# A change to a kernel

A Trainium2 kernel in raw Bass. Each change is traced through the code before it is run; then its result is given, and at the end why.

## The inputs

From the reference program:

~~~python
D_MODEL = 1024
BATCH = 1
SEQ = 1024
DEPTH = 1
PLE_DIM = 256
D_RG = D_MODEL // 2
RG_BLOCKS = 8
RG_BLOCK = D_RG // RG_BLOCKS
CONV_WIDTH = 4
RG_C = 8.0
D_HG = D_MODEL // 2
HG_HEAD_DIM = 128
HG_HEADS = D_HG // HG_HEAD_DIM
HG_CHUNK = 64
D_MIX = D_RG + D_HG
D_IN = 2 * D_RG + 4 * D_HG
EPS = 1e-6
DEPTH_2 = 2
CHUNK = 64
Q_BLOCK = 128
N_A = DEPTH_2 // 2
N_B = DEPTH_2 - N_A
ALPHA = (2.0 * DEPTH_2) ** 0.25
BETA = (8.0 * DEPTH_2) ** -0.25
A_HEAD_DIM = 64
A_HEADS = D_MODEL // A_HEAD_DIM
LORA_W = 64
LORA_A = 64
LORA_G = 128
GN_EPS = 64e-5
B_HEAD_DIM = 64
B_HEADS = D_MODEL // (2 * B_HEAD_DIM)
SUBLN_EPS = 1e-5
REL_BUCKETS = 32
REL_MAX_DIST = 128
D_FF = 4 * D_MODEL
LN_EPS = 1e-5
_drawn_inputs = setup_inputs
def setup_inputs(seed=0):
    out = dict(first_inputs(seed))
    for name, value in second_inputs(seed + 1).items():
        if name != "x":
            out[name + "_2"] = value
    return out
def setup_inputs(seed=0):
    import zlib
    import numpy as np
    out = dict(_drawn_inputs(seed))
    spreads = {}
    factors = {'rg_ba': 8.0,
     'rg_bx': 7.06,
     'hg_lb': 8.0,
     'ple_norm_w': 3.186,
     'b_ple_gate': 3.121,
     'a_w1_2': 8.0,
     'a_w2_2': 8.0,
     'a_a0_2': 7.095,
     'a_k_k_2': 6.255,
     'a_k_a_2': 5.414,
     'a_lnx_g_2': 5.913,
     'a_lnx_b_2': 8.0,
     'b_subln_g_2': 5.21}
    for name, (base, spread) in spreads.items():
        noise = np.random.default_rng([zlib.crc32(name.encode()), seed]).standard_normal(out[name].shape)
        drawn = base * np.exp(spread * noise) if base else spread * noise
        out[name] = __import__('jax').numpy.asarray(drawn.astype(out[name].dtype))
    for name, factor in factors.items():
        out[name] = (out[name] * factor).astype(out[name].dtype)
    return out
~~~

## The kernel

This version passes the check below. Parts that the changes do not touch are left out, as marked.

~~~python
import math
from contextlib import ExitStack
import numpy as np
import concourse.bass as bass
from concourse import mybir
F32, F32R = mybir.dt.float32, mybir.dt.float32r
ALU = mybir.AluOpType
ACT = mybir.ActivationFunctionType
P = 128
T = 1024
D = 1024
KT = D // P
TT = T // P
# ... lines 14 to 17 left out
C = 64
# ... lines 19 to 24 left out
HEAD = 64
HEADS_A = D // HEAD
HEADS_B = D // (2 * HEAD)
# ... lines 28 to 30 left out
LINE = T + P
# ... lines 32 to 43 left out
PAIR = (slice(0, HEAD), slice(HEAD, P))
CONST_AT = {name: sum(n for _, n in CONSTS[:i]) for i, (name, _) in enumerate(CONSTS)}
NCONST = sum(n for _, n in CONSTS)
class Sig:
    def __init__(self, k, name, step=1):
        self.sem, self.step, self.n, self.at = k.ctx.enter_context(k.nc.semaphore(name)), step, 0, {}
        self.k = k
        k.sigs.append(self)
    def mark(self, key):
        self.n += self.step
        assert self.k.counted or key not in self.at, key
        self.at[key] = self.n
        return self.sem, self.step
    def __call__(self, key):
        return self.sem, (self.at[key] if self.k.counted else self.at.get(key, 0))
# ... lines 59 to 61 left out
        self.read = [Sig(k, f"{name}{i}_read") for i in range(len(views))]
# ... lines 63 to 76 left out
    def view(self, key):
        return self.views[self.slot[key]]
    def mark(self, key, i=0):
        return self.read[self.slot[key]].mark((key, i))
    def done(self, key):
        return self.read[self.slot[key]].sem, self.until[key]
# ... lines 83 to 86 left out
        self.do, self.past = do, {}
    def wait_ge(self, sem, value):
        if self.past.get(sem.name, 0) < value:
            self.past[sem.name] = value
            self.do.wait_ge(sem, value)
class Counting:
    def then_inc(self, sem, n):
        return self
    def wait_ge(self, sem, value):
        return self
# ... lines 97 to 100 left out
    def activation(self, *a, **k):
        return self
    def copy(self, *a, **k):
        return self
    def tensor_copy(self, *a, **k):
        return self
    def tensor_tensor(self, *a, **k):
        return self
    def tensor_scalar(self, *a, **k):
        return self
    def scalar_tensor_tensor(self, *a, **k):
        return self
# ... lines 113 to 122 left out
    def dma_start(self, *a, **k):
        return self
# ... lines 125 to 128 left out
def tiles(v, n):
    return v.rearrange("p (k n) -> p k n", n=n)
# ... lines 131 to 144 left out
    done = [0] * len(sides)
    for at in range(1, steps + 1):
# ... lines 147 to 155 left out
    steps = 1
    def tensor(self, pe):
        return iter(())
    def vector(self, ve):
        return iter(())
# ... lines 161 to 169 left out
        self.steps = sum(p.steps for p in phases)
# ... lines 171 to 173 left out
    def vector(self, ve):
        for p in self.phases:
            yield from padded(p.vector(ve), p.steps)
# ... lines 177 to 189 left out
class Core:
    def __init__(self, nc, ctx, a, out_t):
        self.nc, self.ctx, self.out_t, self.a = nc, ctx, out_t, a
        self.sigs, self.slots, self.counted = [], [], False
        def sb(name, words):
            return ctx.enter_context(nc.sbuf_tensor(name, [P, words], F32))
        self.x_t = tiles(sb("x_t", KT * T)[:, :], T)
# ... lines 197 to 205 left out
        self.own = 2 * KT * T
        w_at = 4 * KT * T
        named = {}
        def words_at(word, words, dtype=F32):
            name = f"arena_{dtype.name}_{word}_{words}"
            if name not in named:
                named[name] = nc.alloc_sbuf_tensor_at(name, [P, words], dtype, offset=arena + 4 * word)
            return named[name][:, :]
        self.words_at = words_at
# ... lines 215 to 219 left out
        self.mm = Sig(self, "matmuls")
# ... lines 221 to 225 left out
        self.weights = Weights(self, *[[words_at(w_at + i * WBLK, WBLK, dtype) for i in places]
                                       for places, dtype in ((range(4), F32), (range(4, 8), F32R), (range(4), F32R))])
        self.norm_on_scalar = Sig(self, "norm_on_scalar")
        self.norm_on_vector = Sig(self, "norm_on_vector")
        self.high, self.low_v, self.low_p = Sig(self, "parts_high"), Sig(self, "parts_low_v"), Sig(self, "parts_low_p")
# ... lines 231 to 237 left out
    def area(self, at, n, k=None):
        v = self.words_at(at, n)
        return v if k is None else tiles(v, n // k)
# ... lines 241 to 248 left out
    def dram(self, name, shape):
        return self.nc.dram_tensor(name, shape, F32, kind="Internal").ap()
class Weights:
# ... lines 252 to 254 left out
        self.high, self.low = Sig(k, "weights_high"), Sig(k, "weights_low")
        self.blocks, self.before, self.used_by = [], {}, {}
# ... lines 257 to 259 left out
    def add(self, blocks, before=()):
# ... lines 261 to 275 left out
    def fetch(self, sp, b):
        for i in self.ahead(self.fetched, b, 3):
            if i >= self.n:
                sp.wait_ge(*self.k.mm(self.used_by.get(i - self.n)))
            for over in self.before.get(i, ()):
                sp.wait_ge(*over())
            sp.do.dma_start(self.whole(i), self.blocks[i]).then_inc(*self.block_in[i % self.n].mark(i))
            self.fetched = i + 1
# ... lines 284 to 288 left out
    def lower(self, po, b):
        for i in self.ahead(self.low_up_to, b, 2):
            high, low = self.split(i)
# ... lines 292 to 294 left out
class Product:
    def __init__(self, k, name, blocks, ready, h=None, src=None, kt=KT, ntile=1, before=(), again=None, marks=1):
# ... lines 297 to 303 left out
    def done(self, n):
        return self.k.mm((self.name, self.h, n))
    def over(self):
        return self.done(self.n - 1)
    def view(self, n, h=None):
        unit = self.k.units.view(self.key(n))
        if self.h is not None:
            return unit[:, half(n % 2)]
        return unit if h is None else unit[:, half(h)]
    def mark(self, n, i=0):
        return self.k.units.mark(self.key(n), i if self.h is None else n % 2)
    def read(self, n, i=-1):
        sem, until = self.k.units.done(self.key(n))
        if self.h is None:
            return sem, until if i < 0 else until - self.marks + 1 + i
        return sem, until - (n % 2 == 0 and n < self.n - 1)
    def unit_read(self, n):
        return self.k.units.done(self.key(n))
    def block(self, n):
        return self.first + n // self.ntile
    def tensor(self, pe, n):
# ... lines 325 to 330 left out
        high, low = (tiles(part, self.ntile * P) for part in w.split(b))
# ... lines 332 to 343 left out
class Norm(Phase):
# ... lines 345 to 351 left out
    def parts(self, i):
# ... lines 353 to 402 left out
    steps = 2 + KT
# ... lines 404 to 417 left out
    def vector(self, ve):
        k, name = self.k, self.name
        rstd = k.norm_unit.view((name, "sums"))
        self.inverse(ve, rstd, EPS)
        yield
        yield
        ve.wait_ge(*k.mm((name, "spread")))
        for i in range(KT):
            out = self.x(i) if self.to_x else self.pieces[i % 2]
            if not self.to_x and i >= 2:
                ve.wait_ge(*self.part_ready(i - 2)[0])
            ve.do.scalar_tensor_tensor(out=out, in0=self.x(i), scalar=k.col(self.weight, i), in1=rstd[:, 0:HALF], op0=ALU.mult,
                                       op1=ALU.mult).then_inc(
                *(k.norm_unit.mark((name, "sums")) if i == KT - 1 else k.norm_on_vector.mark((name, "scaled", i))))
            if not self.to_x and i % 2 == 0:
                self.lower(ve, k.low_v, i, out)
            yield
# ... lines 435 to 453 left out
    steps = 1 + KT + 2 + 2 + KT
    def __init__(self, k, name, h, which, acc, work, src, acc_ready, area_free, parts_free=(), split=True):
        super().__init__(k, name, h, acc, work, area_free, parts_free)
        self.which, self.src, self.acc_ready, self.split = which, src, acc_ready, split
# ... lines 458 to 539 left out
        k, x = self.k, tiles(self.k.a["x_t"], T)
# ... lines 541 to 553 left out
    def vector(self, ve):
        ve.wait_ge(*self.k.consts("vec"))
        yield
class Collect(Phase):
    steps = KT
# ... lines 559 to 565 left out
    def vector(self, ve):
        for i in range(KT):
            self.norm.add(ve, i)
            yield
class InProj:
    def __init__(self, k):
# ... lines 572 to 577 left out
        blocks = each(k.a["w_in"])
# ... lines 579 to 587 left out
    steps = KT
    def __init__(self, proj, h):
        self.k, self.proj, self.h, self.product = proj.k, proj, h, proj.by_half[h]
# ... lines 591 to 611 left out
    steps = 4 * JT
    def __init__(self, proj):
        self.k, self.proj, self.product = proj.k, proj, proj.rest
# ... lines 615 to 651 left out
    def vector(self, ve):
        k = self.k
        for j in range(JT):
            yield
        for j in range(JT):
            ve.wait_ge(*self.product.done(JT + j))
            ve.do.tensor_copy(self.proj.f[:, j, :], self.product.view(JT + j)).then_inc(*self.product.mark(JT + j))
            yield
        yield
        for j in range(JT):
            ve.wait_ge(*k.mm(("v_turned", j)))
            ve.do.tensor_copy(self.proj.v_tok[:, :, j * P:(j + 1) * P], tiles(k.units.view(("v_turned", j)), P)).then_inc(
                *k.units.mark(("v_turned", j)))
            yield
# ... lines 666 to 675 left out
        self.on_vector, self.on_scalar = Sig(k, "small_on_vector"), Sig(k, "small_on_scalar")
# ... lines 677 to 704 left out
        ve.do.scalar_tensor_tensor(out=y, in0=poly, scalar=2.0, in1=y, op0=ALU.mult, op1=ALU.add).then_inc(*v.mark("softplus"))
# ... lines 706 to 721 left out
        ac.do.activation(self.z, self.z, ACT.Exp, scale=-1.0).then_inc(*self.on_scalar.mark("z"))
# ... lines 723 to 726 left out
        self.k, self.proj, self.small = k, proj, small
        self.gates = k.tmp.rearrange("p (w j n) -> p w j n", w=2, j=JT)
        self.gate_r, self.gate_i, self.decay, self.mult, self.conv = (k.area(i * T, T) for i in range(8, 13))
        self.on_vector, self.on_scalar = Sig(k, "rg_on_vector"), Sig(k, "rg_on_scalar")
# ... lines 731 to 817 left out
class Hgrn2:
    def __init__(self, k, proj, small):
        self.k, self.proj, self.small = k, proj, small
# ... lines 821 to 823 left out
        self.on_vector, self.on_scalar = Sig(k, "hg_on_vector"), Sig(k, "hg_on_scalar")
# ... lines 825 to 828 left out
    def tensor(self, pe):
        k, v, a = self.k, self.on_vector, self.on_scalar
        pair = lambda x, t: x[:, t * P:(t + 1) * P]
# ... lines 832 to 985 left out
        self.proj = proj
# ... lines 987 to 998 left out
    def vector(self, ve):
        ve.wait_ge(*self.proj.rest.over())
        ve.wait_ge(*self.k.reset_in("reset"))
        self.small.vector(ve)
        by_turns(self.hg.vector(ve), self.rg.vector(ve))
        yield
# ... lines 1005 to 1009 left out
class Out:
    def __init__(self, k, proj, branches):
        self.k, self.branches = k, branches
        at = k.own + KT * T
# ... lines 1014 to 1040 left out
        k, x = self.k, tiles(self.k.a["x_t"], T)
# ... lines 1042 to 1048 left out
    steps = KT
# ... lines 1050 to 1063 left out
    def vector(self, ve):
        for i in range(KT):
            if i % 3 != 2:
                self.lower(ve, self.k.low_v, i)
            yield
# ... lines 1069 to 1074 left out
    steps = KT
    def __init__(self, out, h):
        self.k, self.out, self.h, self.product, self.norm = out.k, out, h, out.out[h], out.norm[h]
# ... lines 1078 to 1085 left out
    def vector(self, ve):
        k = self.k
        for n in range(KT):
            x = self.norm.x(n)
            ve.wait_ge(*self.product.done(n))
            ve.wait_ge(*k.tile_in[self.h][n]("again"))
            ve.do.tensor_tensor(x, self.product.view(n), x, ALU.add).then_inc(*self.product.mark(n))
            if n:
                self.norm.add(ve, n - 1)
            if n == KT - 1:
                self.norm.add(ve, n)
            yield
# ... lines 1098 to 1108 left out
    steps = 2
# ... lines 1110 to 1123 left out
    def vector(self, ve):
        k, out = self.k, self.out
        for i in range(2):
            ve.wait_ge(*k.high(("p", i)))
            ve.do.tensor_tensor(out.p_parts[1][:, i, :], tiles(out.p_raw, T)[:, i, :], out.p_parts[0][:, i, :],
                                ALU.subtract).then_inc(*k.low_v.mark(("p", i)))
            yield
class Ple(Phase):
    steps = KT
    def __init__(self, out):
        self.k, self.out, self.product = out.k, out, out.ple_product
# ... lines 1135 to 1153 left out
    steps = KT
    def __init__(self, out, h):
        self.k, self.out, self.h, self.product, self.norm = out.k, out, h, out.gate_product[h], out.final[h]
# ... lines 1157 to 1183 left out
    def vector(self, ve):
        k, h = self.k, self.h
        for n in range(KT):
            ve.wait_ge(*self.product.read(n))
            ve.wait_ge(*self.out.ple_product.read(n))
            ve.do.tensor_tensor(self.piece(n), self.piece(n), self.out.ple[:, n, half(h)], ALU.mult).then_inc(
                *self.out.gated.mark((h, n)))
            ve.wait_ge(*self.out.gated((h, n)))
            ve.do.tensor_tensor(self.norm.x(n), self.norm.x(n), self.piece(n), ALU.add).then_inc(*self.out.added.mark((h, n)))
            if n:
                self.norm.add(ve, n - 1)
            if n == KT - 1:
                self.norm.add(ve, n)
            yield
# ... lines 1198 to 1201 left out
class MixProj:
    NAMES = ("r", "k", "a", "w", "v", "g")
    MIX = {"r": 0, "w": 1, "k": 2, "v": 3, "a": 4, "g": 5}
    def __init__(self, k, out):
        self.k, self.out = k, out
        a, own = k.a, k.own
# ... lines 1208 to 1218 left out
        self.on_scalar, self.on_vector = Sig(k, "mix_on_scalar"), Sig(k, "mix_on_vector")
# ... lines 1220 to 1223 left out
        self.place = {key: i for i, key in enumerate(self.order)}
        self.parts, self.products = {}, {}
        before = [out.gate_product[h].over for h in range(2)]
        for m in ("r", "k", "v", "g"):
            for h in range(2):
                parts = self.parts[m, h] = MixParts(self, m, h, before[h])
# ... lines 1230 to 1280 left out
        ve.do.scalar_tensor_tensor(out=dst[:, first:], in0=k.x_t[:, j, h * HALF + first - 1:last - 1],
                                   scalar=k.col("a_mu_2", self.MIX[m] * KT + j), in1=dst[:, first:], op0=ALU.mult,
                                   op1=ALU.add).then_inc(*self.on_vector.mark(("mixed", m, h, j)))
# ... lines 1284 to 1286 left out
    def vector(self, ve):
        mix = self.mix
        ve.do.tensor_scalar(mix.rest, mix.k.cols("a_mu_2", 6 * KT), -1.0, 1.0, ALU.mult, ALU.add).then_inc(
            *mix.on_vector.mark("rest"))
        yield
# ... lines 1292 to 1294 left out
        for dst, src in ((mix.lora_in, "lora_in"), (mix.lora_out, "lora_out")):
# ... lines 1296 to 1306 left out
    steps = KT + 1
# ... lines 1308 to 1336 left out
    def vector(self, ve):
        for j in range(KT + 1):
            if j < KT:
                self.mix.shifted_part(ve, self.m, self.h, j, self.piece(j))
            if j and (j - 1) % 3 != 2:
                self.lower(ve, j - 1)
            yield
# ... lines 1344 to 1349 left out
    steps = KT
# ... lines 1351 to 1357 left out
    def vector(self, ve):
        for j in range(KT):
            self.mix.shifted_part(ve, self.m, self.h, j, self.mix.plain[:, j, half(self.h)])
            yield
class MixHalf(Phase):
    steps = KT
    def __init__(self, mix, m, h):
        self.k, self.mix, self.m, self.h, self.product = mix.k, mix, m, h, mix.products[m, h]
# ... lines 1366 to 1388 left out
    def vector(self, ve):
        for n in range(KT):
            if n % 2:
                ve.do.tensor_copy(*self.evacuate(ve, n)).then_inc(*self.product.mark(n))
            yield
# ... lines 1394 to 1398 left out
class LowIn(Phase):
    steps = 2
    def __init__(self, mix, m):
        self.k, self.mix, self.m, self.rows = mix.k, mix, m, LOW_ROWS[m]
# ... lines 1403 to 1406 left out
    def tensor(self, pe):
        k, m, rows, mix = self.k, self.m, self.rows, self.mix
# ... lines 1409 to 1418 left out
    def scalar(self, ac):
        k, m, rows = self.k, self.m, self.rows
# ... lines 1421 to 1427 left out
class LowOut(Phase):
    steps = KT
    def __init__(self, mix, m):
        self.k, self.mix, self.m, self.rows = mix.k, mix, m, LOW_ROWS[m]
    def tensor(self, pe):
        k, m, rows, mix = self.k, self.m, self.rows, self.mix
# ... lines 1434 to 1452 left out
    def vector(self, ve):
        k, mix = self.k, self.mix
        for n in range(KT if self.m == "w" else 0):
            ve.wait_ge(*k.units.done((self.m, n)))
            for h in range(2):
                dst, _ = mix.staged((self.m, h, n))
                ve.do.tensor_scalar(dst, dst, -math.exp(-0.5), None, ALU.mult).then_inc(*mix.on_vector.mark(("w", h, n)))
            yield
# ... lines 1461 to 1467 left out
    steps = 2
# ... lines 1469 to 1488 left out
    def vector(self, ve):
        k, mix = self.k, self.mix
        for h in range(2):
            ve.wait_ge(*k.high(("g_hidden", h)))
            ve.do.tensor_tensor(mix.g_hidden[1][:, 0, half(h)], mix.parts["g", h].piece(0), mix.g_hidden[0][:, 0, half(h)],
                                ALU.subtract).then_inc(*k.low_v.mark(("g_hidden", h)))
            yield
# ... lines 1496 to 1498 left out
class Recurrence(Phase):
    def __init__(self, k, proj):
        self.k, self.proj = k, proj
# ... lines 1502 to 1535 left out
    def block(self, v, j, c):
        return v[:, (j * 2 + c) * P:(j * 2 + c + 1) * P]
# ... lines 1538 to 1541 left out
    def sync(self, sp):
        k, flat = self.k, lambda name, t: self.proj.scratch[name][t].rearrange("p j c -> p (j c)")
# ... lines 1544 to 1618 left out
        ve.do.tensor_tensor(w_, ec_, w_, ALU.subtract).then_inc(*ew.mark(("before", t)))
# ... lines 1620 to 1631 left out
        ve.do.scalar_tensor_tensor(out=t_, in0=a_, scalar=1.0, in1=k_, op0=ALU.subtract, op1=ALU.mult).then_inc(*ew.mark(("k0", t)))
# ... lines 1633 to 1640 left out
        ve.do.scalar_tensor_tensor(out=ar4[:, :, 0, :], in0=chunks(kk_), scalar=-1.0, in1=chunks(w_), op0=ALU.mult,
                                   op1=ALU.mult).then_inc(*ew.mark(("ar_a", t)))
# ... lines 1643 to 1682 left out
        ac.do.activation(self.en_, self.ec_, ACT.Exp, scale=-1.0).then_inc(*ea.mark(("e0", t)))
# ... lines 1684 to 1696 left out
    def scores_pe(self, pe, t):
# ... lines 1698 to 1700 left out
        for c in range(2):
            for h in range(2):
                for s in range(2):
                    bank, rows = main.take(("scores", t, c, h, s)), self.both[s]
# ... lines 1705 to 1858 left out
    def chain_pe(self, pe, t):
        k, ar = self.k, self.ar[t % 2]
        head = lambda v, h: v[:, h * C:(h + 1) * C]
        place = lambda bank, h: bank[self.both[h % 2], h // 2 * C:(h // 2 + 1) * C]
        for c in range(2):
            n, rows = self.chunk(t, c), self.both[c]
# ... lines 1865 to 1906 left out
        for i, rows in enumerate(self.both):
            ac.do.copy(out[:, i], tiles(bank[rows, :], C)).then_inc(*self.chain_s.mark((name, t, c) if i else (name, t, c, 0)))
    def chain_ac(self, ac, t):
        k = self.k
        for c in range(2):
            n, rows = self.chunk(t, c), self.both[c]
# ... lines 1913 to 1993 left out
    def finish_ac(self, ac, t):
# ... lines 1995 to 2005 left out
        for h in range(2):
# ... lines 2007 to 2009 left out
            for i in range(4):
                j = 4 * h + i
                ac.do.activation(self.f2[:, j * P:(j + 1) * P], self.side.view(("y_turned", t, h))[:, i * P:(i + 1) * P], ACT.Identity,
                                 scale=k.col("a_lnx_g_2", j), bias=k.col("a_lnx_b_2", j)).then_inc(
# ... lines 2014 to 2046 left out
    def vector(self, ve):
        ve.wait_ge(*self.proj.over())
        ve.do.memset(self.state, 0.0).then_inc(*self.chain_v.mark("cleared"))
        self.run(ve, self.elementwise_ve, self.scores_ve, self.inverse_ve, self.chain_ve, self.finish_ve)
        yield
# ... lines 2052 to 2069 left out
        self.on_vector = Sig(k, f"{name}_on_vector")
        self.parts = [BranchParts(self, h) for h in range(2)]
        self.product = [Product(k, name, each(w), self.parts[h].ready, h, before=() if h else over) for h in range(2)]
# ... lines 2073 to 2091 left out
    steps = KT
# ... lines 2093 to 2111 left out
    def vector(self, ve):
        for i in range(KT):
            if i % 3 != 2:
                self.lower(ve, self.k.low_v, i)
            yield
# ... lines 2117 to 2122 left out
    steps = KT
    def __init__(self, add, h):
        self.k, self.add, self.h, self.product = add.k, add, h, add.product[h]
# ... lines 2126 to 2133 left out
    def vector(self, ve):
        k, add, h, acc = self.k, self.add, self.h, self.add.acc[:, half(self.h)]
        for n in range(KT):
            res = add.res[:, n, half(h)]
            ve.wait_ge(*self.product.done(n))
            ve.wait_ge(*k.tile_in[h][n](add.name))
            ve.do.scalar_tensor_tensor(out=res, in0=res, scalar=ALPHA, in1=self.product.view(n), op0=ALU.mult,
                                       op1=ALU.add).then_inc(*self.product.mark(n))
            ve.wait_ge(*self.product.read(n))
            if n:
                ve.wait_ge(*add.on_vector(("sum", h, n - 1)))
                ve.do.tensor_tensor(acc, acc, res, ALU.add).then_inc(*add.on_vector.mark(("sum", h, n)))
            else:
                ve.do.tensor_copy(acc, res).then_inc(*add.on_vector.mark(("sum", h, n)))
            yield
# ... lines 2149 to 2156 left out
class Mlp:
    def __init__(self, k, layer, earlier, split):
# ... lines 2159 to 2163 left out
        self.on_vector = Sig(k, f"{self.name}_on_vector")
        self.up, self.down = {}, {}
        for g in range(groups):
            for h in range(2) if g == 0 else [None]:
                self.up[g, h] = Product(k, (self.name, "up", g), each(a["w_up"][layer, g]), earlier[h or 0].part_ready, h, marks=2)
            for h in range(2) if g == self.last else [None]:
                self.down[g, h] = Product(k, (self.name, "down", g), each(a["w_down"][layer, g]), self.hidden_ready(g, h), h,
                                          src=self.hidden)
# ... lines 2172 to 2181 left out
class Up(Phase):
    steps = KT
    def __init__(self, mlp, g, h):
        self.k, self.mlp, self.g, self.product = mlp.k, mlp, g, mlp.up[g, h]
# ... lines 2186 to 2212 left out
    def vector(self, ve):
        k, mlp, g = self.k, self.mlp, self.g
        for n in range(KT):
            for i, h in enumerate(self.product.halves):
                ve.wait_ge(*self.product.read(n, i))
                ve.do.tensor_tensor(k.tmp[:, half(h)], k.tmp[:, half(h)], k.tmp[:, half(h)], ALU.mult).then_inc(
                    *mlp.on_vector.mark(("square", g, n, h)))
            for h in self.product.halves:
                ve.wait_ge(*k.high((mlp.name, g, n, h)))
                ve.do.tensor_tensor(mlp.hidden[1][:, n, half(h)], k.tmp[:, half(h)], mlp.hidden[0][:, n, half(h)],
                                    ALU.subtract).then_inc(*k.low_v.mark((mlp.name, g, n, h)))
            yield
# ... lines 2225 to 2228 left out
class Down(Phase):
    steps = KT
    def __init__(self, mlp, g, h):
        self.k, self.mlp, self.g, self.h, self.product = mlp.k, mlp, g, h, mlp.down[g, h]
# ... lines 2233 to 2244 left out
    def vector(self, ve):
        k, mlp, h = self.k, self.mlp, self.h
        cols = slice(0, T) if h is None else half(h)
        for n in range(KT):
# ... lines 2249 to 2257 left out
            if h is not None:
                ve.wait_ge(*self.product.read(n))
# ... lines 2260 to 2270 left out
class AttnProj:
    def __init__(self, k, earlier):
# ... lines 2273 to 2277 left out
        self.v = Product(k, ("v", "attn"), w_kv[KT:], both_ready)
        self.q = Product(k, ("q", "attn"), each(a["w_q"]), both_ready)
        self.residual = k.dram("residual_attn", [P, KT * T])
        self.q_t = k.x_t
        self.k_parts = tiles(k.words_at(k.own, HEADS_A * T, F32R), T)
# ... lines 2283 to 2288 stand in the diff
                       (Values(self), []), (Queries(self), [])]
    def key_parts(self, n, s, h):
        keys = self.k_parts[:, 2 * n + s, half(h)]
        return keys[PAIR[s]], keys[PAIR[1 - s]]
class SpillResidual(Phase):
    def __init__(self, proj, h):
        self.proj, self.h = proj, h
    def sync(self, sp):
        proj, hs = self.proj, half(self.h)
        sp.wait_ge(*proj.earlier[self.h].x_ready(KT - 1))
        sp.do.dma_start(tiles(proj.residual, T)[:, :, hs], proj.k.x_t[:, :, hs]).then_inc(*proj.spilled[self.h].mark("x"))
        yield
class Keys(Phase):
    steps = KT
    def __init__(self, proj, h):
        self.k, self.proj, self.h, self.product = proj.k, proj, h, proj.keys[h]
    def sync(self, sp):
        for n in range(KT):
            self.k.weights.fetch(sp, self.product.block(n))
# ... lines 2308 to 2312 left out
    def scalar(self, ac):
        proj, h = self.proj, self.h
        for n in range(KT):
            self.k.weights.cast(ac, self.product.block(n))
            ac.wait_ge(*self.product.done(n))
            for s in range(2):
                ac.do.copy(proj.key_parts(n, s, h)[0], self.product.view(n)[PAIR[s]]).then_inc(*proj.key_high.mark((h, n, s)))
            yield
    def vector(self, ve):
        proj, h = self.proj, self.h
        for n in range(KT):
            for s in range(2):
                high, low = proj.key_parts(n, s, h)
                ve.wait_ge(*proj.key_high((h, n, s)))
                ve.do.tensor_tensor(low, self.product.view(n)[PAIR[s]], high, ALU.subtract).then_inc(
                    *(self.product.mark(n) if s else proj.key_low.mark((h, n))))
            yield
# ... lines 2330 to 2333 left out
class Values(Phase):
# ... lines 2335 to 2337 left out
    def sync(self, sp):
        k, proj = self.k, self.proj
        for n in range(KT + 1):
            if n < KT:
                k.weights.fetch(sp, self.product.block(n))
            if n:
                sp.wait_ge(*k.units.done(("v_turned", "attn", n - 1)))
                sp.do.dma_start(proj.v_store[n - 1], k.x_t[:, n - 1, :]).then_inc(*proj.v_stored[(n - 1) % 2].mark(n - 1))
            yield
    def turn(self, pe, j):
        k, key = self.k, ("v_turned", "attn", j)
        out = k.units.take(key)
        pe.wait_ge(*self.product.read(j))
# ... lines 2351 to 2361 left out
    def scalar(self, ac):
        k = self.k
        for n in range(KT):
# ... lines 2365 to 2368 left out
            ac.do.copy(self.proj.buffers[n % 2], self.product.view(n)).then_inc(*self.product.mark(n))
            yield
    def vector(self, ve):
        k = self.k
        yield
        for j in range(KT):
            key = ("v_turned", "attn", j)
            ve.wait_ge(*k.mm(key))
            for spilled in self.proj.spilled:
                ve.wait_ge(*spilled("x"))
            ve.do.tensor_copy(tiles(k.x_t[:, j, :], P), tiles(k.units.view(key), P)).then_inc(*k.units.mark(key))
            yield
    def gpsimd(self, po):
        for n in range(KT):
# ... lines 2383 to 2406 stand in the diff
            self.k.weights.lower(po, self.product.block(n))
            yield
class Heads(Phase):
# ... lines 2410 to 2416 stand in the diff
        self.lines = k.dram("bias_lines", [HEADS_B, P, LINE])
# ... lines 2418 to 2431 stand in the diff
        return (b + 1) * P
    def at(self, h, b):
        return h * TT + b
    def before(self, h, b, by):
        i = self.at(h, b) - by
        return self.blocks[i] if i >= 0 else None
    def run(self, *stages):
        for i in range(len(self.blocks) + len(stages) - 1):
            for late, stage in enumerate(stages):
                if 0 <= i - late < len(self.blocks):
                    stage(*self.blocks[i - late])
    def sync(self, sp):
        k = self.k
        sp.wait_ge(*self.proj.q.over())
        for dst, src in ((self.one_hot, k.a["one_hot"]), (self.rel, k.a["rel_bias"]),
                         (self.lam, k.a["lam"].broadcast_to([P, 4 * HEAD]))):
            sp.do.dma_start(dst, src).then_inc(*self.bias_in.mark(src.tensor.name))
# ... lines 2449 to 2469 stand in the diff
        for h in range(HEADS_B):
            for i in range(3):
                unit = k.units.take(("line", h, i))
                pe.wait_ge(*k.units.free(("line", h, i)))
                pe.do.matmul(unit[:, 0:third], self.rel[:, h:h + 1].broadcast_to([BUCKETS, P]),
# ... lines 2475 to 2480 left out
                 lambda h, b: self.weigh_pe(pe, h, b), lambda h, b: self.give_back_pe(pe, h, b))
        yield
    def scores_pe(self, pe, h, b):
        k, n, q = self.k, self.n(b), self.q[(self.at(h, b) // 2) % 2]
# ... lines 2485 to 2493 stand in the diff
                    done = pe.do.matmul(unit[:, c0:min(c0 + HALF, n)], q[:, s, w, at],
                                        self.proj.k_parts[:, 2 * h + s, c0:min(c0 + HALF, n)], start=w == 1, stop=w == 0,
                                        skip_group_check=True)
            done.then_inc(*k.mm.mark(("scored", h, b, s)))
    def turn_pe(self, pe, h, b):
        k, row = self.k, self.rows[self.at(h, b) % 3][0]
# ... lines 2500 to 2505 left out
    def weigh_pe(self, pe, h, b):
        k, attn = self.k, self.turned[self.at(h, b) % 2]
        bank = self.out.take((h, b))
        pe.wait_ge(*self.turn_unit.done((h, b)))
        pe.wait_ge(*self.v_in[h % 2](h))
# ... lines 2511 to 2514 left out
        done.then_inc(*k.mm.mark(("weighed", h, b)))
# ... lines 2516 to 2525 left out
    def scalar(self, ac):
        k, third = self.k, LINE // 3
        for h in range(HEADS_B):
            for i in range(3):
                ac.wait_ge(*k.mm(("line", h, i)))
                if h >= 2:
                    ac.wait_ge(*self.line_stored[h % 2](h - 2))
                ac.do.copy(self.lines_sb[h % 2][:, i * third:(i + 1) * third], k.units.view(("line", h, i))[:, 0:third]).then_inc(
                    *k.units.mark(("line", h, i)))
        ac.wait_ge(*self.on_vector("dots"))
        ac.do.activation(self.dots, self.dots, ACT.Exp).then_inc(*self.on_scalar.mark("dots"))
# ... lines 2537 to 2560 stand in the diff
            row = rows[s][:, 0:self.n(b)]
            ac.do.activation(row, row, ACT.Exp, bias=st[:, 2 + s:3 + s], accum_out=st[:, 4 + s:5 + s]).then_inc(
                *self.on_scalar.mark(("exp", h, b, s)))
    def turn_ac(self, ac, h, b):
        k, i, n = self.k, self.at(h, b), self.n(b)
        ac.wait_ge(*k.mm(("turned", h, b)))
        if i >= 2:
            ac.wait_ge(*k.mm(("weighed", *self.before(h, b, 2))))
        ac.do.copy(self.turned[i % 2][:, 0:n], self.turn_unit.view((h, b))[:, 0:n]).then_inc(*self.turn_unit.mark((h, b)))
    def weigh_ac(self, ac, h, b):
        k, at = self.k, slice(b * P, (b + 1) * P)
# ... lines 2572 to 2574 left out
        ac.do.activation(k.tmp[:, at], self.o[h % 2][:, at], ACT.Square, accum_out=self.sums[:, b:b + 1]).then_inc(
            *self.on_scalar.mark(("square", h, b)))
        if b == TT - 1:
            ac.wait_ge(*self.on_vector(("inverse", h)))
            ac.do.activation(self.rstd, self.rstd, ACT.Sqrt).then_inc(*self.on_scalar.mark(("root", h)))
    def vector(self, ve):
        k, lam, v = self.k, self.lam, self.on_vector
        ve.wait_ge(*self.bias_in(k.a["lam"].tensor.name))
        for i in range(2):
            ve.do.tensor_tensor(lam[:, i * HEAD:(i + 1) * HEAD], lam[:, 2 * i * HEAD:(2 * i + 1) * HEAD],
                                lam[:, (2 * i + 1) * HEAD:(2 * i + 2) * HEAD], ALU.mult).then_inc(*v.mark(("lam", i)))
            ve.wait_ge(*v(("lam", i)))
        ve.do.reduce_sum(self.dots, tiles(lam[:, 0:2 * HEAD], HEAD), mybir.AxisListType.X).then_inc(*v.mark("dots"))
        ve.wait_ge(*self.on_scalar("dots"))
        ve.do.tensor_tensor(self.nlam, self.dots[:, 1:2], self.dots[:, 0:1], ALU.subtract).then_inc(*v.mark("nlam0"))
        ve.wait_ge(*v("nlam0"))
        ve.do.tensor_scalar(self.nlam, self.nlam, -LAMBDA_INIT, None, ALU.add).then_inc(*v.mark("nlam"))
        ve.wait_ge(*self.line_stored[0](HEADS_B - 2))
        ve.wait_ge(*self.line_stored[1](HEADS_B - 1))
# ... lines 2594 to 2596 left out
    def scores_ve(self, ve, h, b):
        k, v, i, n = self.k, self.on_vector, self.at(h, b), self.n(b)
        st, rows, bias = self.stat[i % 4], self.rows[i % 3], self.bias[h % 2]
        ve.wait_ge(*self.window_in[h % 2](h))
        ve.wait_ge(*self.on_pool(("bias", h)))
# ... lines 2602 to 2605 left out
        for s in range(2):
            ve.wait_ge(*k.mm(("scored", h, b, s)))
# ... lines 2608 to 2610 left out
        for s in range(2):
            ve.wait_ge(*self.score.done((h, b, s)))
        ve.do.tensor_scalar(st[:, 2:4], st[:, 0:2], -1.0, None, ALU.mult).then_inc(*v.mark(("ntop", h, b)))
    def combine_ve(self, ve, h, b):
        v, i, n = self.on_vector, self.at(h, b), self.n(b)
        st, rows = self.stat[i % 4], self.rows[i % 3]
        inv, ratio, total = st[:, 0:2], st[:, 6:7], st[:, 4:6]
        ve.wait_ge(*self.on_scalar(("exp", h, b, 1)))
        ve.do.reciprocal(inv, total).then_inc(*v.mark(("inv", h, b)))
        ve.wait_ge(*v(("inv", h, b)))
        ve.do.scalar_tensor_tensor(out=ratio, in0=inv[:, 1:2], scalar=self.nlam, in1=total[:, 0:1], op0=ALU.mult,
                                   op1=ALU.mult).then_inc(*v.mark(("ratio", h, b)))
        ve.wait_ge(*v(("ratio", h, b)))
        ve.do.scalar_tensor_tensor(out=rows[0][:, 0:n], in0=rows[1][:, 0:n], scalar=ratio, in1=rows[0][:, 0:n], op0=ALU.mult,
                                   op1=ALU.add).then_inc(*v.mark(("combined", h, b)))
    def weigh_ve(self, ve, h, b):
        k, v, st = self.k, self.on_vector, self.stat[self.at(h, b) % 4]
        ve.wait_ge(*k.mm(("weighed", h, b)))
# ... lines 2629 to 2632 left out
        if b == TT - 1:
            ve.wait_ge(*self.on_scalar(("square", h, b)))
            if h:
                ve.wait_ge(*v(("normed", h - 1)))
            ve.do.tensor_scalar(self.rstd, self.sums, 1.0 / (2 * HEAD), SUBLN_EPS, ALU.mult, ALU.add).then_inc(
                *v.mark(("variance", h)))
            ve.wait_ge(*v(("variance", h)))
            ve.do.reciprocal(self.rstd, self.rstd).then_inc(*v.mark(("inverse", h)))
    def give_back_ve(self, ve, h, b):
        if b < TT - 1:
            return
        k, v, o = self.k, self.on_vector, self.o[h % 2]
# ... lines 2645 to 2673 stand in the diff
    steps = LayerNorm.steps
    def __init__(self, k, norm, h):
        self.k, self.norm, self.h = k, norm, h
    def sync(self, sp):
        k, hs = self.k, half(self.h)
        for i in range(KT):
            sp.wait_ge(*self.norm.x_ready(i))
            sp.do.dma_start(k.out_t[:, i, hs], k.x_t[:, i, hs]).then_inc(*k.tile_in[self.h][i].mark("out"))
# ... lines 2682 to 2690 left out
def phases_of(k):
# ... lines 2692 to 2698 left out
    mix_out = AddBranch(k, "mix_out", 0, a["w_o"], k.x_t, lambda i: wkv.y_ready(TT - 1), mix.residual, mix.spilled, wkv_over)
# ... lines 2700 to 2702 left out
    heads_over = [lambda: heads.o_ready(HEADS_B - 1)]
    attn_out = AddBranch(k, "attn_out", 2, a["w_bo"], attn.q_t, heads.o_ready, attn.residual, attn.spilled, heads_over)
# ... lines 2705 to 2715 left out
        def vector(ve):
            for phase, beside in phases:
                weave(phase.vector(ve), phase.steps, [(p.vector(ve), p.steps) for p in beside])
# ... lines 2719 to 2736 left out
def shape_constants():
    i, j = np.arange(P)[:, None], np.arange(P)[None, :]
    strict, upto = (i % C) < (j % C), (i % C) <= (j % C)
    parts = {
# ... lines 2741 to 2806 left out
~~~

## The check

Each version is built for the chip and then run in the instruction-level simulator with its race detector on. The run must end, and the outputs must be finite and agree with the reference within bounds. A version can fail by a data race, a semaphore race, a deadlock, NaN or inf, wrong values, a read of memory that it has not written, or a refusal by the build. The simulator fills memory that was never written with NaN and refuses most reads of bytes that still belong to an earlier tile. The race detector takes semaphore waits and drains, with what follows from them, as order. Queue order serves between TensorE's matmuls and transposes, except in the row-tile case below; on another engine it does not order a compute instruction's write after an earlier compute instruction's read, whatever the distance. It also counts as data races, when nothing orders them, two engines on one PSUM bank and 32-partition quadrant, reads included; two matmuls from different row tiles of one tiling mode into one bank and quadrant; and two Pool instructions in which different Q7 cores both read or both write the same 16 partitions, the cores being counted from each operand's start partition. A wait on an engine's compute instruction covers its earlier compute instructions. Most reads of SBUF or PSUM bytes last written under another tensor's name are refused, padding included.

## Change 1, to the kernel above

~~~diff
--- before.py
+++ after.py
@@ -2283,6 +2283,9 @@
         self.v_store = k.dram("v", [HEADS_B, P, T])
         self.buffers = [k.tmp, k.reset]
         self.spilled = [Sig(k, f"spilled_attn_{h}", 16) for h in ("a", "b")]
+        self.q_store = k.dram("queries", [HEADS_B, P, 4 * T])
+        self.q_stored = [Sig(k, f"q{i}_stored", 16) for i in range(2)]
+        self.query_high, self.query_low = Sig(k, "query_high"), Sig(k, "query_low")
         self.v_stored = [Sig(k, f"v{i}_stored", 16) for i in range(2)]
         self.key_high, self.key_low = Sig(k, "key_high"), Sig(k, "key_low")
         self.phases = [(Keys(self, 0), [Chain(earlier[1], SpillResidual(self, 1)), SpillResidual(self, 0)]), (Keys(self, 1), []),
@@ -2383,24 +2386,53 @@
             self.k.weights.lower(po, self.product.block(n))
             yield
 class Queries(Phase):
-    steps = KT
+    steps = KT + 1
     def __init__(self, proj):
         self.k, self.proj, self.product = proj.k, proj, proj.q
+        flat = proj.k.x_t.rearrange("p j n -> p (j n)").bitcast(F32R)
+        self.parts = [flat[:, i * 4 * T:(i + 1) * 4 * T].rearrange("p (b s w n) -> p b s w n", s=2, w=2, n=2 * P) for i in range(2)]
+    def place(self, n, s, w, rows):
+        return self.parts[n % 2][rows, :, s, w, :]
+    def drawn(self, n, s):
+        return tiles(self.product.view(n)[PAIR[s]], 2 * P)
     def sync(self, sp):
-        for n in range(KT):
-            self.k.weights.fetch(sp, self.product.block(n))
+        k, proj = self.k, self.proj
+        for n in range(KT + 1):
+            if n < KT:
+                k.weights.fetch(sp, self.product.block(n))
+            if n:
+                sp.wait_ge(*self.product.read(n - 1))
+                sp.do.dma_start(tiles(proj.q_store[n - 1], T), k.x_t[:, (n - 1) % 2 * 4:(n - 1) % 2 * 4 + 4, :]).then_inc(
+                    *proj.q_stored[(n - 1) % 2].mark(n - 1))
             yield
     def tensor(self, pe):
         for n in range(KT):
             self.product.tensor(pe, n)
             yield
     def scalar(self, ac):
+        proj = self.proj
         for n in range(KT):
             self.k.weights.cast(ac, self.product.block(n))
             ac.wait_ge(*self.product.done(n))
-            ac.wait_ge(*self.proj.v_stored[n % 2](n))
-            ac.do.activation(self.proj.q_t[:, n, :], self.product.view(n), ACT.Copy, scale=HEAD ** -0.5).then_inc(
-                *self.product.mark(n))
+            for j in range(4 * n, 4 * n + 4) if n < 2 else ():
+                ac.wait_ge(*proj.v_stored[j % 2](j))
+            if n >= 2:
+                ac.wait_ge(*proj.q_stored[n % 2](n - 2))
+            for s in range(2):
+                for w in range(2):
+                    ac.do.activation(self.place(n, s, w, PAIR[s if w == 0 else 1 - s]), self.drawn(n, s), ACT.Copy,
+                                     scale=HEAD ** -0.5).then_inc(*proj.query_high.mark((n, s, w)))
+            yield
+    def vector(self, ve):
+        proj = self.proj
+        for n in range(KT):
+            for s in range(2):
+                high = self.place(n, s, 0, PAIR[s])
+                ve.wait_ge(*proj.query_high((n, s, 1)))
+                for w in range(2):
+                    ve.do.scalar_tensor_tensor(out=self.place(n, s, w, PAIR[1 - s if w == 0 else s]), in0=self.drawn(n, s),
+                                               scalar=HEAD ** -0.5, in1=high, op0=ALU.mult, op1=ALU.subtract).then_inc(
+                        *(self.product.mark(n) if s and w else proj.query_low.mark((n, s, w))))
             yield
     def gpsimd(self, po):
         for n in range(KT):
@@ -2410,7 +2442,6 @@
     def __init__(self, k, proj):
         self.k, self.proj, self.q_t = k, proj, proj.q_t
         work = [k.area(i * T, T) for i in range(14)]
-        q_words = k.words_at(14 * T, 2 * T, F32R)
         self.one_hot = k.area(0, LINE)[0:BUCKETS, :]
         self.lines_sb = [k.area((2 + 2 * i) * T, LINE) for i in range(2)]
         self.rel, self.lam = k.area(6 * T, HEADS_B)[0:BUCKETS, :], k.area(7 * T, 4 * HEAD)
@@ -2418,14 +2449,16 @@
         self.dots, self.nlam = k.small[:, 0:2], k.small[:, 2:3]
         self.bias, self.rows = work[0:2], [work[i:i + 2] for i in (2, 4, 6)]
         self.turned, self.o, self.v = work[8:10], work[10:12], work[12:14]
-        self.q = [q_words[:, i * T:(i + 1) * T].rearrange("p (s w n) -> p s w n", s=2, w=2) for i in range(2)]
+        self.q_at = [k.area((14 + i) * T, T) for i in range(2)]
+        self.q = [v.bitcast(F32R).rearrange("p (s w n) -> p s w n", s=2, w=2) for v in self.q_at]
         self.stat = [k.small[:, 8 + 8 * i:16 + 8 * i] for i in range(4)]
         self.sums, self.rstd = k.small[:, 40:48], k.small[:, 48:56]
         self.score = Slots(k, "score", [k.bank(0, 2), k.bank(2, 2)])
         self.turn_unit = Slots(k, "turned", [k.bank(4, 2)])
         self.out = Slots(k, "weighed", [k.bank(6), k.bank(7)])
         self.bias_in, self.line_stored = Sig(k, "bias_in", 16), [Sig(k, f"line{i}_stored", 16) for i in range(2)]
-        self.window_in, self.v_in = ([Sig(k, f"{n}{i}_in", 16) for i in range(2)] for n in ("bias_window", "head_v"))
+        self.window_in, self.v_in, self.q_in = ([Sig(k, f"{n}{i}_in", 16) for i in range(2)]
+                                                for n in ("bias_window", "head_v", "head_q"))
         self.on_scalar, self.on_vector, self.on_pool = (Sig(k, f"heads_on_{e}") for e in ("scalar", "vector", "pool"))
         self.blocks = [(h, b) for h in range(HEADS_B) for b in range(TT)]
     def n(self, b):
@@ -2449,21 +2482,37 @@
         for h in range(HEADS_B):
             sp.wait_ge(*k.units.done(("line", h, 2)))
             sp.do.dma_start(self.lines[h], self.lines_sb[h % 2]).then_inc(*self.line_stored[h % 2].mark(h))
-        for h in range(HEADS_B):
-            i = h % 2
-            window = bass.AP(tensor=self.lines.tensor, offset=self.lines[h].offset + P - 1, ap=[[LINE - 1, P], [1, T]])
-            sp.wait_ge(*self.line_stored[0](HEADS_B - 2))
-            sp.wait_ge(*self.line_stored[1](HEADS_B - 1))
-            sp.wait_ge(*self.on_vector("nlam"))
-            if h >= 2:
-                sp.wait_ge(*self.score.done((h - 2, TT - 1, 1)))
-            sp.do.dma_start(self.bias[i], window).then_inc(*self.window_in[i].mark(h))
-            for j in range(2):
-                sp.wait_ge(*self.proj.v_stored[j](KT - 2 + j))
-            if h >= 2:
-                sp.wait_ge(*k.mm(("weighed", h - 2, TT - 1)))
-            sp.do.dma_start(self.v[i], self.proj.v_store[h]).then_inc(*self.v_in[i].mark(h))
-        yield
+        sp.wait_ge(*self.line_stored[0](HEADS_B - 2))
+        sp.wait_ge(*self.line_stored[1](HEADS_B - 1))
+        sp.wait_ge(*self.on_vector("nlam"))
+        self.fetch_head(sp, 0)
+        self.fetch_queries(sp, 0)
+        self.fetch_queries(sp, 1)
+        self.fetch_head(sp, 1)
+        for i in range(2, len(self.blocks) // 2):
+            self.fetch_queries(sp, i)
+            h, pair = divmod(i, TT // 2)
+            if pair == 2 and 1 <= h < HEADS_B - 1:
+                self.fetch_head(sp, h + 1)
+        yield
+    def fetch_head(self, sp, h):
+        k, i = self.k, h % 2
+        window = bass.AP(tensor=self.lines.tensor, offset=self.lines[h].offset + P - 1, ap=[[LINE - 1, P], [1, T]])
+        if h >= 2:
+            sp.wait_ge(*self.score.done((h - 2, TT - 1, 1)))
+        sp.do.dma_start(self.bias[i], window).then_inc(*self.window_in[i].mark(h))
+        for j in range(2):
+            sp.wait_ge(*self.proj.v_stored[j](KT - 2 + j))
+        if h >= 2:
+            sp.wait_ge(*k.mm(("weighed", h - 2, TT - 1)))
+        sp.do.dma_start(self.v[i], self.proj.v_store[h]).then_inc(*self.v_in[i].mark(h))
+    def fetch_queries(self, sp, i):
+        h, pair = divmod(i, TT // 2)
+        sp.wait_ge(*self.proj.q_stored[h % 2](h))
+        if i >= 2:
+            h2, p2 = divmod(i - 2, TT // 2)
+            sp.wait_ge(*self.k.mm(("scored", h2, 2 * p2 + 1, 1)))
+        sp.do.dma_start(self.q_at[i % 2], self.proj.q_store[h][:, pair * T:(pair + 1) * T]).then_inc(*self.q_in[i % 2].mark(i))
     def tensor(self, pe):
         k, third = self.k, LINE // 3
         pe.wait_ge(*self.bias_in(self.k.a["lam"].tensor.name))
@@ -2485,9 +2534,7 @@
         at = slice((b % 2) * P, (b % 2 + 1) * P)
         for s in range(2):
             unit = self.score.take((h, b, s))
-            for half_q in range(2):
-                pe.wait_ge(*self.on_scalar(("q_copied", h, b // 2, half_q)))
-                pe.wait_ge(*self.on_pool(("q_low", h, b // 2, half_q)))
+            pe.wait_ge(*self.q_in[(self.at(h, b) // 2) % 2](self.at(h, b) // 2))
             pe.wait_ge(*self.score.free((h, b, s)))
             for w in (1, 0):
                 for c0 in range(0, n, HALF):
@@ -2537,24 +2584,8 @@
         self.run(lambda h, b: self.scores_ac(ac, h, b), lambda h, b: None, lambda h, b: self.turn_ac(ac, h, b),
                  lambda h, b: self.weigh_ac(ac, h, b))
         yield
-    def queries_ac(self, ac, h, pair):
-        k, i = self.k, h * TT // 2 + pair
-        q, src = self.q[i % 2], self.q_t[:, h, pair * 2 * P:(pair + 1) * 2 * P]
-        ac.wait_ge(*self.proj.q.read(h))
-        if i >= 2:
-            h2, p2 = divmod(i - 2, TT // 2)
-            ac.wait_ge(*k.mm(("scored", h2, 2 * p2 + 1, 1)))
-        for s in range(2):
-            own, other = PAIR[s], PAIR[1 - s]
-            ac.do.copy(q[:, s, 0, :][own], src[own]).then_inc(*self.on_scalar.mark(("q_high", h, pair, s)))
-            ac.do.copy(q[:, s, 1, :][other], src[own]).then_inc(*self.on_scalar.mark(("q_copied", h, pair, s)))
     def scores_ac(self, ac, h, b):
-        k, i = self.k, self.at(h, b)
-        if i == 0:
-            self.queries_ac(ac, 0, 0)
-        if b % 2 == 0 and i + 2 < len(self.blocks):
-            h2, b2 = self.blocks[i + 2]
-            self.queries_ac(ac, h2, b2 // 2)
+        i = self.at(h, b)
         st, rows = self.stat[i % 4], self.rows[i % 3]
         ac.wait_ge(*self.on_vector(("ntop", h, b)))
         for s in range(2):
@@ -2645,29 +2676,17 @@
         ve.wait_ge(*self.on_scalar(("root", h)))
         ve.do.tensor_tensor(tiles(o, P), tiles(o, P), spread(self.rstd, P), ALU.mult).then_inc(*v.mark(("normed", h)))
         ve.wait_ge(*k.mm(("o_turned", h)))
+        for i in range(2):
+            ve.wait_ge(*self.proj.q_stored[i](KT - 2 + i))
         ve.do.tensor_scalar(self.q_t[:, h, :], self.turn_unit.view(("o", h)), k.col("b_subln_g_2"), 1.0 - LAMBDA_INIT, ALU.mult,
                             ALU.mult).then_inc(*self.turn_unit.mark(("o", h)))
     def gpsimd(self, po):
         self.run(lambda h, b: self.scores_po(po, h, b))
         yield
     def scores_po(self, po, h, b):
-        i = self.at(h, b)
         if b == 0:
             po.wait_ge(*self.window_in[h % 2](h))
             po.do.memset(self.bias[h % 2][0:C, T - C:T], NEG).then_inc(*self.on_pool.mark(("bias", h)))
-        if i == 0:
-            self.queries_po(po, 0, 0)
-        if b % 2 == 0 and i + 2 < len(self.blocks):
-            h2, b2 = self.blocks[i + 2]
-            self.queries_po(po, h2, b2 // 2)
-    def queries_po(self, po, h, pair):
-        q, src = self.q[(h * TT // 2 + pair) % 2], self.q_t[:, h, pair * 2 * P:(pair + 1) * 2 * P]
-        for s in range(2):
-            own, other = PAIR[s], PAIR[1 - s]
-            po.wait_ge(*self.on_scalar(("q_copied", h, pair, s)))
-            high = q[:, s, 0, :][own]
-            po.do.tensor_tensor(q[:, s, 1, :][own], src[own], high, ALU.subtract).then_inc(*self.on_pool.mark(("q_low1", h, pair, s)))
-            po.do.tensor_tensor(q[:, s, 0, :][other], src[own], high, ALU.subtract).then_inc(*self.on_pool.mark(("q_low", h, pair, s)))
     def o_ready(self, i):
         return self.turn_unit.done(("o", i))
 class Store(Phase):
~~~

### Trace

1. The diff, hunk by hunk.
   - AttnProj: DRAM `q_store` [8, 128, 4096]; semaphores `q_stored` (two, step 16), `query_high`, `query_low`.
   - Queries: steps 8 to 9. Scalar and vector write split queries into `x_t`, seen as two F32R halves of 4096 words. Sync stores each head.
   - Heads init: `q_words` becomes `q_at`, two F32 areas at words 14T and 15T, read through `bitcast(F32R)`; new `q_in`.
   - Heads sync: `fetch_head` and `fetch_queries` replace the head loop.
   - `scores_pe`: waits on `q_in` instead of `q_copied` and `q_low`.
   - `queries_ac` and `queries_po` go; `give_back_ve` gains two `q_stored` waits.

2. Layout. `"p (b s w n)"` over 4096 words with s=2, w=2, n=256 gives b=4, strides 1024/512/256/1. `place(n, s, w, rows)` is [64, 4, 256], and `drawn` turns 1024 PSUM columns into [64, 4, 256]. Block b of the store is one pair of query blocks. `q_store[h][:, pair * T:(pair + 1) * T]` is therefore 1024 words ordered s, w, n, as `"p (s w n)"` reads them. For at(h,b)=13: index 6, h=1, pair 2, `at`=128:256, which is queries 640 to 767 and equals b=5. It closes.

3. Are the split halves in the right rows? Scalar writes high at w=0 on `PAIR[s]` and at w=1 on `PAIR[1-s]`. Vector writes low at w=0 on `PAIR[1 - s]` and at w=1 on `PAIR[s]`. The removed code had high in `q[:, s, 0][own]` and `q[:, s, 1][other]`, low in the two remaining places. Same arrangement. Both parts use HEAD ** -0.5, and low is `in0*scale - high`, so their sum is the scaled query. All 128 rows of every (b, s, w) are written before the store.

4. Who frees the old bytes of `x_t`? Scalar n=0 writes words 0 to 4095, tiles 0 to 3, and waits `v_stored` for j=0,1,2,3. At n=1 it waits j=4..7 for tiles 4 to 7. Those DMAs follow the vector copies, which waited on both spills. At n=2 it waits `q_stored[0](0)`, at n=7 `q_stored[1](5)`. Vector writes only after `query_high((n, s, 1))`, so it inherits these. Closed.

5. Vector reads high on `PAIR[s]` at w=0 after waiting for the (n,s,1) copy; that wait covers (n,s,0). PSUM: could scalar and vector meet in one bank and quadrant? With n=3, s=0, vector reads partitions 0 to 63 only after scalar's two s=0 reads. Scalar then reads 64 to 127, other quadrants. For s=1 vector waits for the last scalar read of that unit, and scalar's next read is unit n=4. The PSUM page puts the collision at bank × quadrant, so none arises here.

6. Release: one `product.mark(n)` on (s=1, w=1). The vector instruction follows all scalar reads of the unit through its wait, so the slot count of one holds. One PSUM and one SBUF input is legal for VectorE, and both start in the same partitions.

7. Store: at step n sync waits `self.product.read(n - 1)`, then moves `x_t` tiles `(n - 1) % 2 * 4` to +4 into [128, 4, 1024]. n-1=0 uses tiles 0..3; 7 uses tiles 4..7, matching `parts[n % 2]`. Two DMAs never share one semaphore in flight: store 2 needs scalar n=2, which waited for store 0. Values are 16, 32, 48, 64 per semaphore.

8. Does the ring of waits in Queries close into a cycle? Scalar n=2 needs store 0; store 0 needs vector 0, hence scalar 0 and PE 0. Before store 0, sync runs `fetch` for block 1, ahead by 3; a block reuses the place of block i-4, so it waits for this product's own matmul of n=0. No instruction of n=2 is needed. What `ahead` does near the last block is left out, and those calls are the same eight as before. Generators shorter than `steps` already occur in Values, which yields differently per engine.

9. Legality. `q_at` is written by DMA as F32 from F32 DRAM, so no cast happens; the DMA page of the Trainium skill says an F32R destination would always cast, needing GpSimd. The F32 view avoids that. PE reads the same tensor through a bitcast, so the name stays the same. The bits were rounded by F32R outputs before the store. Whether a builder check asks for an F32R producer directly in front of the matmul is not visible; the Trainium skill does not say.

10. First write of `q_at`: bytes 14T to 16T could hold the normalised parts read by the projections. Sync first waits `self.proj.q.over()`, the last projection matmul. `own` starts at 16T, so the keys are untouched.

11. Fetches. i=0,1 go without a buffer wait; i=2 waits scored (0,1,1); i=17 waits scored for i=15, h2=3, p2=3, b=7; i=31 waits for 29: (7,3,1). PE waits `q_in[index % 2](index)`. A fetch follows the scores that waited for its predecessor, so each semaphore has one DMA in flight. The DRAM read follows `q_stored[h % 2](h)`.

12. Could `fetch_head` block a fetch that its own condition needs? `fetch_head(2)` runs after i=6 and waits score.done (0,7,1) and weighed (0,7), block 7. Scalar's weigh stage is three iterations late, so weighing needs roughly scores of block 10 or 11, index 5, fetched before. `fetch_head(7)` runs after i=26 and needs block 47, with queries up to block 53 fetched. Heads 0 and 1 are fetched first, 2 to 7 in the loop: all eight. The exact PE stages are left out, but even a few later blocks fit. No cycle.

13. Bias and v overwrites: `bias[0:2]` lies on `one_hot`; the line and `nlam` waits stand before head 0. The h-2 waits remain inside `fetch_head`. Pool's memset still waits `window_in`, and vector waits on it.

14. Did the removed waits order the score banks against line units? PE's first score now follows `q_in(0)`, issued after sync waited `units.done(("line", 7, 2))`. That is scalar's last line copy and covers the earlier ones. Query units read by vector were freed before the line matmuls reused them through `units.free`. So banks 0 to 7 are clear.

15. Removed scalar waits on `scored`: `scores_ac` still waits `ntop`, itself behind both score reads. For `sums`, head h+1 block 0 is squared at iteration 8(h+1)+3, after its `ntop`, while the variance of h came at 8h+10 on vector. Ordered if vector's weigh stage is three late, as scalar's is; the lines that wait inside `weigh_ac` are left out.

16. `give_back_ve` writes `x_t[:, h, :]`: the waits q_stored[0](6) and q_stored[1](7) are the full totals, 64 each, so every store has read `x_t`. Later readers use `o_ready`.

17. Semaphores grow by six; the total cannot be formed from the printed lines. SBUF does not grow.

18. Weighing: no race, cycle or wrong index was found. The riskiest access is the overwriting of `x_t` by heads 0 and 1 while values are still being stored, closed by `for j in range(4 * n, 4 * n + 4) if n < 2 else ()`. What remains is the build: the bitcast F32R operand filled by DMA, and the semaphore total. The forecast is a pass.

Verdict before the run: it passes the check (chance of passing: 77 in 100).

### Result

The version passed the check. It also gave the right result on a Trainium2 chip.

## Why change 1 passed

A near version read memory that it had not written, or went out of bounds:

~~~text
RuntimeError: Attempt to read data for sbuf tensor arena_float32r_14336_2048_120 (id: 85) accessed memory that's potentially conflicting with
  - arena_float32_14336_1024_126 (line 212, 
~~~

From that version to this one:

~~~diff
--- before.py
+++ after.py
@@ -2443,5 +2443,4 @@
         self.k, self.proj, self.q_t = k, proj, proj.q_t
         work = [k.area(i * T, T) for i in range(14)]
-        q_words = k.words_at(14 * T, 2 * T, F32R)
         self.one_hot = k.area(0, LINE)[0:BUCKETS, :]
         self.lines_sb = [k.area((2 + 2 * i) * T, LINE) for i in range(2)]
@@ -2452,5 +2451,5 @@
         self.turned, self.o, self.v = work[8:10], work[10:12], work[12:14]
         self.q_at = [k.area((14 + i) * T, T) for i in range(2)]
-        self.q = [q_words[:, i * T:(i + 1) * T].rearrange("p (s w n) -> p s w n", s=2, w=2) for i in range(2)]
+        self.q = [v.bitcast(F32R).rearrange("p (s w n) -> p s w n", s=2, w=2) for v in self.q_at]
         self.stat = [k.small[:, 8 + 8 * i:16 + 8 * i] for i in range(4)]
         self.sums, self.rstd = k.small[:, 40:48], k.small[:, 48:56]
~~~

The easiest place to break was the name under which TensorE reads the query buffers. `sp.do.dma_start(self.q_at[i % 2], ...)` fills the areas at words 14T and 15T. The matmul in `scores_pe` reads `q[:, s, w, at]`.

`self.q = [v.bitcast(F32R).rearrange(...) for v in self.q_at]` keeps both on one tensor, so the bytes read are bytes last written under the same name.

The near version still built `q_words = k.words_at(14 * T, 2 * T, F32R)` and cut `self.q` from it. `words_at` names tensors by dtype, word and length. 14 * 1024 = 14336 and 2 * 1024 = 2048, which gives the `arena_float32r_14336_2048` of the message. The DMA's first buffer is `arena_float32_14336_1024`, the conflicting tensor. The reader is likely that matmul, since the message does not print the instruction.

The deciding rule is the check's: most reads of SBUF or PSUM bytes last written under another tensor's name are refused. The message shows it applied. The addresses are equal, so the fault is one of naming. In the kernel before the change `q_words` was sound: ScalarE and Pool wrote the query parts through `self.q` itself, the view that TensorE read.

The trace in hindsight. Step 9 decided it: "PE reads the same tensor through a bitcast, so the name stays the same". The near version's message confirms that reason. Step 18 nevertheless ranked the overwriting of `x_t` as riskiest.



The pass settles step 9's doubt about an F32R operand filled by DMA, and step 17's about six more semaphores (two `q_stored`, `query_high`, `query_low`, two `q_in`). The chip run agrees for the first.

Steps 8, 12 and 15 leaned on left-out lines: `ahead`, the TensorE stages, and the waits in `weigh_ac`. Step 10's "could hold the normalised parts" was a guess about earlier contents.

To carry over. When a change moves the writing of a buffer from compute engines to a DMA with another dtype, check that the reader's view derives from the very tensor the DMA writes, by `bitcast`, and not from a second allocation over the same bytes.
